# A change to a kernel

A Trainium2 kernel in raw Bass. Each change is traced through the code before it is run; then its result is given, and at the end why.

## The inputs

From the reference program:

~~~python
D_MODEL = 1024
BATCH = 1
SEQ = 256
DEPTH = 2
N_MIXERS = 2
N_RWKV = (DEPTH + N_MIXERS - 1) // N_MIXERS
N_NSA = DEPTH // N_MIXERS
N_VRES = N_RWKV - 1
NORM_EPS = 1e-6
MLP_HIDDEN = 4 * D_MODEL
RWKV_HEAD_DIM = 64
RWKV_HEADS = D_MODEL // RWKV_HEAD_DIM
RWKV_GN_EPS = 64e-5
LORA_DECAY = max(32, int(round(1.8 * D_MODEL ** 0.5 / 32)) * 32)
LORA_ICLR = max(32, int(round(1.8 * D_MODEL ** 0.5 / 32)) * 32)
LORA_VRES = max(32, int(round(1.3 * D_MODEL ** 0.5 / 32)) * 32)
LORA_GATE = max(32, int(round(0.6 * D_MODEL ** 0.8 / 32)) * 32)
NSA_HEAD_DIM = 64
NSA_HEADS = D_MODEL // NSA_HEAD_DIM
NSA_KV_HEADS = NSA_HEADS // 4
NSA_GROUP = NSA_HEADS // NSA_KV_HEADS
CMP_BLOCK = 32
CMP_STRIDE = 16
CMP_HIDDEN = 2 * NSA_HEAD_DIM
SLC_BLOCK = 64
N_SELECT = 16
WINDOW = 512
Q_BLOCK = 64
SEL_BIG = 1e9
NSA_Q_COLS = NSA_HEADS * NSA_HEAD_DIM
NSA_KV_COLS = NSA_KV_HEADS * NSA_HEAD_DIM
NSA_IN_COLS = NSA_Q_COLS + 6 * NSA_KV_COLS + 3 * NSA_HEADS
~~~

The reference program's inputs, by name, type and shape:

~~~text
x: float32 [1, 256, 1024]
mix_norm: float32 [2, 1024]
mlp_norm: float32 [2, 1024]
mlp_w1: float32 [2, 1024, 4096]
mlp_w2: float32 [2, 4096, 1024]
rwkv_mu: float32 [1, 6, 1024]
rwkv_w_in: float32 [1, 1024, 3072]
rwkv_w0: float32 [1, 1024]
rwkv_w1: float32 [1, 1024, 64]
rwkv_w2: float32 [1, 64, 1024]
rwkv_a0: float32 [1, 1024]
rwkv_a1: float32 [1, 1024, 64]
rwkv_a2: float32 [1, 64, 1024]
rwkv_v0: float32 [0, 1024]
rwkv_v1: float32 [0, 1024, 32]
rwkv_v2: float32 [0, 32, 1024]
rwkv_g1: float32 [1, 1024, 160]
rwkv_g2: float32 [1, 160, 1024]
rwkv_k_k: float32 [1, 1024]
rwkv_k_a: float32 [1, 1024]
rwkv_r_k: float32 [1, 16, 64]
rwkv_ln_w: float32 [1, 1024]
rwkv_ln_b: float32 [1, 1024]
rwkv_w_out: float32 [1, 1024, 1024]
nsa_w_in: float32 [1, 1024, 2608]
nsa_cmp_pe: float32 [1, 2, 32, 64]
nsa_cmp_w1: float32 [1, 2, 2048, 128]
nsa_cmp_w2: float32 [1, 2, 128, 64]
nsa_q_norm: float32 [1, 64]
nsa_k_norm: float32 [1, 3, 64]
nsa_w_out: float32 [1, 1024, 1024]
~~~

## The kernel

This version passes the check below. Parts that the changes do not touch are left out, as marked.

~~~python
import math
from contextlib import ExitStack
import concourse.bass as bass
import numpy as np
from concourse import mybir
P = 128
D = 1024
T = 256
FT = D // P
TT = T // P
HID = 4 * D
HT = HID // P
HD = 64
H = D // HD
# ... lines 15 to 20 stand in the diff
CB, CS = 32, 16
NB = T // CS - 1
NQ, NKV = D, HKV * HD
NG = 3 * H
EPS, GN_EPS = 1e-6, 64e-5
# ... lines 26 to 28 left out
FLOOR = -1e25
SLOPES = [2.0 ** (-8.0 * (h + 1) / H) for h in range(H)]
UE = 1024
RING = 4
GW = 256
# ... lines 34 to 53 stand in the diff
    dist = []
    for q in range(TT):
        d = (q * P + i)[:, None] - np.arange((q + 1) * P)[None, :]
        dist.append(np.where(d >= 0, d, FAR))
    cols["dist"] = np.concatenate(dist, 1)
    end = np.arange(16) * CS + CB - 1
    adc = np.empty((P, TT, H, 16))
    for q in range(TT):
        d = (q * P + i)[:, None] - end[None, :]
        d = np.where((d >= 0) & (np.arange(16) < NB)[None, :], d, FAR)
        for h in range(H):
            adc[:, q, h] = -SLOPES[h] * d
    cols["adc"] = adc.reshape(P, -1)
    cols["unit"] = np.eye(P)
    cols["shift"] = np.eye(P, k=1) - np.eye(P)
    cols["last"] = (i[:, None] == P - 1) & (np.arange(2)[None, :] == 0)
    at, off = {}, 0
    for n, v in cols.items():
        at[n] = (off, v.shape[1])
        off += v.shape[1]
    return np.concatenate([np.asarray(v, np.float32) for v in cols.values()], 1), at
# ... lines 75 to 82 stand in the diff
CONST_N = _o
def rwkv_nsa_trunk(nc, t, out):
    f32, r32 = mybir.dt.float32, mybir.dt.float32r
    ALU = mybir.AluOpType
    ACT = mybir.ActivationFunctionType
# ... lines 88 to 91 left out
    def place(name, shape, off=None, dt=f32):
        size = 4 * int(np.prod(shape[1:]))
        if off is None:
            off = base[0]
            base[0] = (off + size + 63) // 64 * 64
        return nc.alloc_sbuf_tensor_at(name, shape, dt, offset=off)
# ... lines 98 to 110 left out
    off = lambda n, b=0: blk + n * BLK + b
# ... lines 112 to 124 left out
    R, K, V = (place(n, [P, FT, T], off(4 + i)) for i, n in enumerate("RKV"))
# ... lines 126 to 139 left out
    sq2 = place("sq2", [P, FT, T], off(15))
    E1 = place("E1", [P, FT, T], off(15))
    E2 = CSm
    E3 = Sg
    kkr = place("kkr", [P, 2, C], misc + 4224)
    AR = place("AR", [P, FT, NCH, 2, C], off(7))
    BK = place("BK", [P, FT, NCH, 2, C], off(9))
# ... lines 147 to 162 stand in the diff
    XS = [place(f"XS{n}", [P, FT // 2, 2, C], misc + 128 + 2048 * n) for n in range(2)]
    STt = [place(f"STt{n}", [P, FT // 2, C], roots + 1024 * n) for n in range(2)]
    ST = [[place(f"ST{n}{b}", [P, FT // 2, C], misc + 4224 + 2048 * n + 1024 * b) for b in range(2)] for n in range(2)]
    spread = place("spread", [P, D], misc + 8320)
# ... lines 167 to 177 left out
    cw2 = place("cw2", [P, 2, 2, HD], off(14))
    gw = place("gw", [P, FT, NG], off(14, 1024))
    perow = place("perow", [2 * CB, 2, HD], off(14, 2560))
# ... lines 181 to 197 left out
    nrq = place("nrq", [P, TT, H], misc + 4224 + 128)
    qsl = place("qsl", [P, TT, 4], misc + 4224 + 256)
    slp = place("slp", [P, 4], misc + 4224 + 384)
    rqT = place("rqT", [H, T], misc + 5248)
    kct = place("kct", [P, 2, T], off(5, 4096))
    vblk = place("vblk", [P, HKV, 4 * HD], off(7))
    Sc = place("Sc", [P, TT, H, 32], off(8))
    PcT = place("PcT", [P, TT, HKV, P], off(8, 4096))
    csm = place("csm", [P, 4, TT, H], off(7, 4096))
# ... lines 207 to 213 left out
    ps = ctx.enter_context(nc.psum_tensor("ps", [P, 8, 512], f32))
    def cc(name, p0=0, p1=P):
        o, w = CONST_AT[name]
        return cst[p0:p1, o:o + w]
# ... lines 218 to 241 left out
    G0, EV0, n, ev = {}, {}, 0, {"act": 0, "dve": 0}
# ... lines 243 to 253 left out
    def sem(name):
        if name not in sems:
            sems[name] = ctx.enter_context(nc.semaphore(name))
        return sems[name]
    with ctx:
# ... lines 259 to 262 left out
        ev_act = sem("ev_act")
# ... lines 264 to 266 left out
        def _(sp):
# ... lines 268 to 271 left out
            def load(u, src):
                s = u % RING if isinstance(u, int) else None
                dst = raw[:, s, :].rearrange("p (k n) -> p k n", n=GW)
                if u >= RING:
                    sp.wait_ge(lo_ready, u - RING + 1)
                sp.dma_start(dst, src).then_inc(raw_in[s], 16)
# ... lines 278 to 299 left out
            def compress_piece(n):
                cs = sem("cmp_in")
                if n == 0:
                    sp.wait_ge(ev_dve, EV0["o0"] + 4)
                if n < 4:
                    a, b = n // 2, n % 2
                    src = t["nsa_cmp_w1"][0].rearrange("b (a l d) m -> a d b l m", a=2, l=CB // 2)[a]
                    sp.dma_start(cw1[64 * a:64 * a + 64, b, :, :], src[:, b, :, :]).then_inc(cs, 16)
# ... lines 308 to 340 left out
        def _(pe):
# ... lines 342 to 401 left out
            def hsel(k):
# ... lines 403 to 466 left out
            quarter_sums(6, lambda k: sq2[:, k, :], range(FT)).then_inc(sem("kk_pe"), 1)
            def between_v(g):
# ... lines 469 to 475 left out
                if g == 2:
                    pe.wait_ge(sem("rk"), 1)
                    pe.wait_ge(sem("kkn_used"), 1)
                    for j in range(4):
                        last = mm(ps[:, 4 + j, :], cc("pair"), t11[:, 2 * j:2 * j + 2, :], start=True, stop=True)
                    last.then_inc(sem("kk_pe"), 1)
            def b_k(c):
                b = 4 + 2 * (c % 2)
                for k in range(FT):
                    last = nc.tensor.transpose(ps[:, b + k // 4, (k % 4) * P:(k % 4 + 1) * P],
                                               BK[:, k, c, :, :], cc("ident"))
                last.then_inc(sem("bkT"), 1)
            def after_v(u):
                if u == 6:
                    pe.wait_ge(sem("bk_ready"), 2)
                    pe.wait_ge(sem("rk_copied"), 1)
# ... lines 492 to 506 stand in the diff
                for n in range(0, 8, 2):
                    k = half * FT // 2 + n // 2
                    if half:
                        pe.wait_ge(sem("g_masked"), n + 2)
                    for c in range(NCH):
                        for e in range(2):
# ... lines 513 to 593 stand in the diff
            def hk(half):
                for k_ in range(FT // 2):
                    for e in range(2):
                        k = half * FT // 2 + k_
                        yield k_, k, e, 2 * k_ + e, slice((2 * k + e) * HD, (2 * k + e + 1) * HD)
            def gn_mean(c):
# ... lines 600 to 603 left out
                mm(ps[:, 6, :], cc("center"), AR[:, :, c, 1, :], start=True, stop=True).then_inc(sem("mean_pe"), 1)
            def gn_var(c):
                pe.wait_ge(sem("y_sq"), c + 1)
                for k in range(FT):
                    last = mm(ps[0:H, 7, 0:C], hsel(k), YQ[:, k, :], start=(k == 0), stop=(k == FT - 1))
# ... lines 609 to 614 left out
            def xs_values(c):
                for half in range(2):
# ... lines 617 to 620 left out
                    for k_, k, e, hd, cols in hk(half):
                        last = mm(ps[at(e), 3 * half, k_ * C:(k_ + 1) * C], Gs[half][:, hd, c, 0:C], UV[:, c, cols],
# ... lines 623 to 625 left out
            def xs_state(c):
                for half in range(2):
                    pe.wait_ge(sem(f"st_ready{half}"), c)
                    for k_, k, e, hd, cols in hk(half):
                        last = mm(ps[at(e), 3 * half, k_ * C:(k_ + 1) * C], AR[at(e), k, c, 0, :],
                                  ST[half][(c - 1) % 2][at(e), k_, :], start=False, stop=True, skip_group_check=True)
# ... lines 632 to 684 left out
            def mlp_pe(n1, n2, hi, lo, x, i_norm):
# ... lines 686 to 692 left out
                with pe.Fori(1, 8) as i:
                    for g in range(2):
                        pe.wait_ge(ev_dve, i * 2 + (EV0[n1] + g - 1))
# ... lines 696 to 698 left out
                done = 0 if n1 == "a1" else 16
                with pe.Fori(0, 2) as i:
                    for g in range(2):
                        pe.wait_ge(ev_dve, i * 2 + (EV0[n2] + g - 1))
                        for j in range(8):
                            if g == 0:
                                pe.wait_ge(sem("hid_ready"), done + 2 * j + 2)
# ... lines 706 to 727 left out
            def between_q(g):
# ... lines 729 to 744 left out
                if g == 2:
                    pe.wait_ge(sem("kd_ready"), 4)
                    pe.wait_ge(sem("hid_rows"), 1)
                    nc.tensor.transpose(ps[:, 7, 0:P], ht[:, :], cc("ident")).then_inc(sem("rows_T"), 1)
# ... lines 749 to 756 left out
            def values(j):
                bank = 6 + j // 2
# ... lines 759 to 796 left out
            def weighted(n):
                j, q, b = items[n]
                g = n // 2
                bank = 6 + g % 2
# ... lines 801 to 820 left out
                    last = nc.tensor.transpose(ps[:, 7, j * P:(j + 1) * P], Sc[:, q, 4 * j:4 * j + 4, :], cc("ident"))
# ... lines 822 to 824 left out
            mm(ps[:, 4, 0:HKV * 16], cc("pair"), gu[:, 0, :], start=True, stop=True).then_inc(sem("nsa_pe"), 1)
# ... lines 826 to 836 left out
                last = nc.tensor.transpose(ps[0:H, 4, q * P:(q + 1) * P], nrq[:, q, :], cc("ident"))
# ... lines 838 to 863 left out
                    last = nc.tensor.transpose(ps[:, 5, q * T + n * P:q * T + (n + 1) * P], kct[:, n, q * P:(q + 1) * P], cc("ident"))
# ... lines 865 to 868 left out
            for n in range(1, len(items)):
# ... lines 870 to 878 left out
                if n == 1:
                    pe.wait_ge(ev_act, EV0["vv"] + 1)
                weighted(n - 1)
                if n == 1:
                    pe.wait_ge(ev_act, EV0["vv"] + 2)
# ... lines 884 to 889 left out
            for q in range(TT):
                for k in range(FT):
                    if q == 0 and k % 2 == 0:
                        pe.wait_ge(ev_dve, EV0["b2"] + k // 2 + 1)
# ... lines 894 to 897 left out
        def _(act):
# ... lines 899 to 906 left out
            def split(u):
# ... lines 908 to 911 left out
                A(whi[:, s, :], raw[:, s, :], ACT.Copy).then_inc(hi_ready, 1)
# ... lines 913 to 915 left out
            def evac8(name, dst, after_first=None):
                for g in range(4):
                    act.wait_ge(unit_used, U0[name] + 2 * g + 2)
                    A(dst[:, 2 * g:2 * g + 2, :], ps[:, 2 * (g % 2):2 * (g % 2) + 2, 0:T], ACT.Copy).then_inc(ev_act, 1)
# ... lines 920 to 931 left out
            def gain_upper(i, name, res, m):
                act.wait_ge(ev_dve, EV0[res] + m + 1)
                for k in (2 * m, 2 * m + 1):
                    A(xh[0][:, k, :], h[:, k, :], ACT.Copy, scale=pv(name, k)).then_inc(sem("xh_part"), 1)
# ... lines 936 to 944 left out
            def upper(x, b, n):
                act.wait_ge(sem("mix_ready"), MIX0[x] + n + 1)
                A(xh[b][:, 2 * n:2 * n + 2, :], mixd[b][:, 2 * n:2 * n + 2, :], ACT.Copy).then_inc(sem("xh_ready"), 1)
# ... lines 948 to 964 left out
            def evac_of(name, dst, g):
                act.wait_ge(unit_used, U0[name] + 2 * g + 2)
                A(dst[:, 2 * g:2 * g + 2, :], ps[:, 2 * (g % 2):2 * (g % 2) + 2, 0:T], ACT.Copy).then_inc(ev_act, 1)
# ... lines 968 to 983 left out
            A(hwa[LD:LD + LI, :], ps[LD:LD + LI, 6, 0:T], ACT.Copy).then_inc(sem("lora_act"), 1)
            ahead(U0["k"] + 1)
            for n in range(4):
                upper("v", 0, n)
# ... lines 988 to 1005 left out
            A(sq2[:, :, :], KK[:, :, :], ACT.Square).then_inc(sem("kksq"), 1)
# ... lines 1007 to 1013 left out
            evac_of("v", V, 0)
            ahead(U0["v"])
            ahead(U0["v"] + 1)
            for g in range(4):
                act.wait_ge(sem("up_pe"), FT + g + 1)
                b = 4 + 2 * (g % 2)
                A(Gt[:, 2 * g:2 * g + 2, :], ps[:, b:b + 2, 0:T], ACT.Copy).then_inc(sem("up_out"), 1)
# ... lines 1021 to 1023 left out
            A(E2[:, :, :], CSm[:, :, :], ACT.Exp, scale=DECAY).then_inc(sem("e2_ready"), 1)
            evac_of("v", V, 1)
            ahead(U0["v"] + 2)
            A(E3[:, :, :], Sg[:, :, :], ACT.Exp, scale=-DECAY).then_inc(sem("e3_ready"), 1)
            ahead(U0["v"] + 3)
# ... lines 1029 to 1061 stand in the diff
                act.wait_ge(sem("mean_pe"), c + 1)
                A(YQ[:, :, :], quarter(ps[:, 6, :]), ACT.Square).then_inc(sem("y_sq"), 1)
                if c:
                    act.wait_ge(sem("y_scaled"), c)
                A(YC[:, :, :], quarter(ps[:, 6, :]), ACT.Copy).then_inc(sem("yc"), 1)
            def gn_sqrt(c):
                act.wait_ge(sem("var_pe"), c + 1)
                A(rst[:, C:2 * C], ps[0:H, 7, 0:C], ACT.Sqrt, bias=tiny[0:H, 1:2], scale=1.0 / HD).then_inc(sem("y_std"), 1)
            def gn_upper(c):
# ... lines 1071 to 1074 left out
                A(yh[:, :, c * C:(c + 1) * C], YF[c % 2][:, :, :], ACT.Copy).then_inc(sem("yh_ready"), 1)
            for c in range(NCH):
                for half in range(2):
# ... lines 1078 to 1080 left out
                    A(XS[half][0:HD, :, 0, :], quarter(ps[0:HD, 3 * half, 0:GW]), ACT.Copy).then_inc(sem(f"x_even{half}"), 1)
# ... lines 1082 to 1084 left out
                A(UV[0:HD, c, 0:512], ps[0:HD, 1, :], ACT.Copy).then_inc(sem("u_sb0"), 1)
# ... lines 1086 to 1088 left out
                for half in range(2):
                    act.wait_ge(sem(f"y_pe{half}"), c + 1)
                    A(AR[:, half * 4:half * 4 + 4, c, 1, :], quarter(ps[:, 3 * half + 2, 0:GW]), ACT.Copy)\
# ... lines 1092 to 1105 left out
            def mlp_act(n1, n2, i_norm, base_, after):
                def split_of(i, gg, j):
# ... lines 1108 to 1110 left out
                    A(whi[:, 2 * gg + j, :], raw[:, 2 * gg + j, :], ACT.Copy).then_inc(hi_ready, 1)
                def square(i, gg):
                    act.wait_ge(ev_dve, i * 2 + (EV0[n1] + gg + 1))
# ... lines 1114 to 1144 left out
            act.wait_ge(ev_dve, EV0["ks"] + 2)
# ... lines 1146 to 1152 left out
            A(qkr[:, 2, :], ps[:, 7, 0:C], ACT.Sqrt, bias=tiny[:, 0:1], scale=1.0 / HD).then_inc(sem("k_root"), 1)
            act.wait_ge(sem("gelu_in"), 1)
            A(gt[:, :], gt[:, :], ACT.Sigmoid, scale=GELU_A).then_inc(sem("gelu_sig"), 1)
            def square_q(half):
                part = slice(4 * half, 4 * half + 4)
                act.wait_ge(ev_dve, EV0["q"] + 2 * half + 2)
# ... lines 1159 to 1161 left out
            for b in range(2):
                for e in range(2):
                    act.wait_ge(sem("kd_ready"), 2 * b + e + 1)
                    own, other = (slice(HD * x, HD * x + HD) for x in (e, 1 - e))
                    view = kd[:, b, :, :].rearrange("p (m a) t -> p m a t", a=2)
                    A(view[other, :, e, :], view[own, :, e, :], ACT.Copy).then_inc(sem("kd_copied"), 1)
# ... lines 1168 to 1174 left out
            for a in range(4):
                o = vblk[32 * a:32 * a + 32, :, a * HD:(a + 1) * HD]
                i_ = ps[32 * a:32 * a + 32, 5, 128:128 + HKV * HD].rearrange("p (j n) -> p j n", n=HD)
                A(o, i_, ACT.Copy).then_inc(sem("vblk_r"), 1)
            act.wait_ge(sem("nsa_pe"), NSA_PE["kc"])
            A(gu[:, 1, :], ps[:, 4, 0:HKV * 16], ACT.Sqrt, bias=tiny[:, 0:1], scale=1.0 / HD).then_inc(sem("kcrs"), 1)
# ... lines 1181 to 1184 left out
            A(rqT[:, :], ps[0:H, 4, 0:T], ACT.Copy, scale=-1.0).then_inc(sem("rqT_ready"), 1)
            def values(b):
# ... lines 1187 to 1190 left out
                A(vt[:, b, 1, :], ps[:, 6 + b, GW:2 * GW], ACT.Copy, scale=ri[:, T + 1:T + 2]).then_inc(ev_act, 1)
            def compressed_copy(q):
                act.wait_ge(sem("nsa_pe"), NSA_PE[f"pct{q}"])
                A(PcT[:, q, :, :].rearrange("p j n -> p (j n)"), ps[:, 7, :], ACT.Copy).then_inc(sem("pct_r"), 1)
# ... lines 1195 to 1206 left out
            def pt_copy(n):
# ... lines 1208 to 1211 left out
                A(PT[:, n % 2, :, 0:q + 1, :].rearrange("p i s t -> p s i t"),
                  ps[:, 4:5 + q, :].rearrange("p s (i t) -> p s i t", t=P), ACT.Copy).then_inc(sem("pt_read"), 1)
            def out_upper(g):
                j, q = g // 2, g % 2
                act.wait_ge(sem("pv_pe"), 2 * g + 2)
                A(xh[1][:, 2 * j:2 * j + 2, q * P:(q + 1) * P], ps[:, 6 + g % 2, 0:2 * P].rearrange("p (m t) -> p m t", t=P),
                  ACT.Copy).then_inc(sem("att_upper"), 1)
            for n in range(len(items) + 2):
# ... lines 1220 to 1223 left out
                if n == 1:
                    act.wait_ge(sem("nsa_pe"), NSA_PE["kct"])
                    A(kct[:, :, :], ps[:, 5, :].rearrange("p (n t) -> p n t", t=T), ACT.Copy).then_inc(sem("kct_copied"), 1)
# ... lines 1227 to 1249 left out
        def _(dve):
# ... lines 1251 to 1267 left out
            v.memset(tiny[:, 3:4], HD * EPS).then_inc(sem("eps_set"), 1)
# ... lines 1269 to 1282 left out
            def lower(x, b, n):
# ... lines 1284 to 1287 left out
            def add_residual(res, g):
                v.tensor_tensor(h[:, 2 * g:2 * g + 2, :], h[:, 2 * g:2 * g + 2, :],
                                ps[:, 2 * (g % 2):2 * (g % 2) + 2, 0:T], ALU.add).then_inc(ev_dve, 1)
# ... lines 1291 to 1355 left out
            dve.wait_ge(ev_act, EV0["k"] + 4)
# ... lines 1357 to 1360 left out
                step(v.tensor_tensor_scan(CSm[:, k, :], cc("chunk"), Sg[:, k, :], 0.0, ALU.mult, ALU.add))
# ... lines 1362 to 1373 left out
            step(v.scalar_tensor_tensor(K[:, :, :], t11[:, :, :], 1.0, K[:, :, :], ALU.add, ALU.mult))
# ... lines 1375 to 1384 left out
            step(v.tensor_tensor(arv(AR, 1), ch(R), ch(E1), ALU.mult))
            step(v.tensor_copy(PC[:, :, :], E1[:, :, :].rearrange("p k (c n) -> p k c n", n=C)[:, :, :, C - 1]))
            dve.wait_ge(sem("e2_ready"), 1)
            step(v.tensor_tensor(arv(BK, 1), ch(K), ch(E2), ALU.mult))
# ... lines 1389 to 1391 left out
            dve.sem_inc(sem("ar_ready"), 1)
# ... lines 1393 to 1400 left out
            v.tensor_tensor(arv(BK, 0), ch(Ai), ch(E2), ALU.mult).then_inc(sem("bk_ready"), 1)
            dve.wait_ge(sem("e3_ready"), 1)
            step(v.scalar_tensor_tensor(arv(AR, 0), ch(KK), -1.0, ch(E3), ALU.mult, ALU.mult))
            settle()
# ... lines 1405 to 1468 stand in the diff
                dve.wait_ge(sem("y_std"), c + 1)
                v.reciprocal(rst[:, 0:C], rst[:, C:2 * C]).then_inc(sem("y_rstd"), 1)
            def gn_scale(c):
                dve.wait_ge(sem("rstd_pe"), c + 1)
# ... lines 1473 to 1478 left out
            for c in range(NCH):
                for half in range(2):
# ... lines 1481 to 1483 left out
                    v.tensor_copy(XS[half][HD:P, :, 1, :], ps[HD:P, 3 * half, 0:GW].rearrange("p (k n) -> p k n", n=C))\
# ... lines 1485 to 1488 left out
                v.tensor_copy(UV[0:HD, c, 512:1024], ps[0:HD, 4, :]).then_inc(sem("u_sb1"), 1)
                if c < NCH - 1:
                    for half in range(2):
                        dve.wait_ge(sem(f"s_pe{half}"), c + 1)
                        s_in = ps[:, 3 * half, 0:GW].rearrange("p (k n) -> p k n", n=C)
                        pc = PC[:, half * 4:half * 4 + 4, c:c + 1].broadcast_to([P, FT // 2, C])
                        if c:
                            step(v.tensor_tensor(STt[half][:, :, :], s_in, ST[half][(c - 1) % 2][:, :, :], ALU.add))
# ... lines 1497 to 1505 left out
            def late(c):
                return YF[c % 2][:, :, :], slice(c * C, (c + 1) * C)
# ... lines 1508 to 1517 left out
            v.tensor_tensor(y, y, t11[:, :, tok], ALU.add).then_inc(sem("y_last"), 1)
# ... lines 1519 to 1529 left out
            v.tensor_tensor(y, y, t11[:, :, tok], ALU.add).then_inc(sem("y_last"), 1)
            late_lower(NCH - 1)
            def residual(name, i, gain, x):
                for g in range(4):
                    dve.wait_ge(unit_used, U0[name] + 2 * g + 2)
                    dve.wait_ge(ev_dve, EV0[name] + g)
# ... lines 1536 to 1548 left out
            def mlp_dve(n1, n2, base_, after):
                def turn(i, gg):
# ... lines 1551 to 1553 left out
                    dve.wait_ge(ev_dve, i * 2 + (EV0[n1] + gg + 1))
# ... lines 1555 to 1565 left out
                for g in range(4):
# ... lines 1567 to 1573 left out
                    dve.wait_ge(ev_dve, EV0[n2] + g)
# ... lines 1575 to 1584 left out
            def scaled(name, g, dst):
                dve.wait_ge(unit_used, U0[name] + 2 * g + 2)
                v.tensor_tensor(dst, ps[:, 2 * (g % 2):2 * (g % 2) + 2, 0:T], normal(2), ALU.mult).then_inc(ev_dve, 1)
# ... lines 1588 to 1605 left out
            dve.wait_ge(ev_dve, EV0["kc"] + 2)
            for b in range(2):
                for j in range(HKV):
                    e, m = j % 2, j // 2
                    for half in range(2):
                        src = kv[HD * e:HD * e + HD, b, m, CS * half:CS * half + CS * NB].rearrange("p (n l) -> p l n", l=CS)
# ... lines 1612 to 1636 left out
            for b in range(2):
                for e in range(2):
                    src = slice(HD * e, HD * e + HD)
# ... lines 1640 to 1732 left out
            def coefficient(n):
                j, q, b = items[n]
                hs = slice(4 * j, 4 * j + 4)
# ... lines 1736 to 1740 left out
            def out_lower(g):
                j, q = g // 2, g % 2
                part = (slice(None), slice(2 * j, 2 * j + 2), slice(q * P, (q + 1) * P))
# ... lines 1744 to 1770 left out
            mlp_dve("b1", "b2", 16, None)
        @block.gpsimd
        def _(pool):
            g = nc.gpsimd
# ... lines 1775 to 1796 stand in the diff
            g.memset(UV[0:HD, :, :], 0.0).then_inc(sem("u_zero"), 1)
            def wide(name):
                return par[:, pcol[name]:pcol[name] + FT].unsqueeze(2).broadcast_to([P, FT, T])
            fold = sem("gate_folded")
            g.tensor_tensor(t11[:, :, :], t11[:, :, :], wide("ln_b"), ALU.add).then_inc(fold, 1)
# ... lines 1802 to 1806 left out
            for c in range(NCH - 2):
                pool.wait_ge(sem("y_scaled"), c + 1)
                tok = slice(c * C, (c + 1) * C)
# ... lines 1810 to 1812 left out
                g.tensor_tensor(y, y, t11[:, :, tok], ALU.add).then_inc(sem("y_gated"), 1)
# ... lines 1814 to 1821 left out
            for n, (q, b) in enumerate([(q, b) for _ in range(HKV) for q in range(TT) for b in range(2)]):
# ... lines 1823 to 1826 left out
                g.tensor_tensor(x, x, cof[:, q, b, 4 * j:4 * j + 4].unsqueeze(2).broadcast_to([P, 4, w]), ALU.mult)\
# ... lines 1828 to 1831 left out
_VECTORS = ["mix_norm", "mlp_norm", "rwkv_mu", "rwkv_w0", "rwkv_a0", "rwkv_k_k", "rwkv_k_a", "rwkv_r_k", "rwkv_ln_w", "rwkv_ln_b"]
_HEAD_VECTORS = ["nsa_q_norm", "nsa_k_norm"]
def kernel(**inputs):
# ... lines 1835 to 1842 left out
    rows = [np.asarray(inputs[name]).reshape(-1, P) for name in _VECTORS]
    rows += [np.tile(np.asarray(inputs[name]).reshape(-1, HD), (1, 2)) for name in _HEAD_VECTORS]
# ... lines 1845 to 1847 left out
    consts, at = constants()
    assert at == CONST_AT and consts.shape[1] == CONST_N
    arrays["in_consts"] = consts
    aps["consts"] = nc.dram_tensor("in_consts", consts.shape, mybir.dt.float32, kind="ExternalInput").ap()
# ... lines 1852 to 1859 left out
~~~

## The check

Each version is built for the chip and then run in the instruction-level simulator with its race detector on. The run must end, and the outputs must be finite and agree with the reference within bounds. A version can fail by a data race, a semaphore race, a deadlock, NaN or inf, wrong values, a read of memory that it has not written, or a refusal by the build. The simulator fills memory that was never written with NaN and refuses most reads of bytes that still belong to an earlier tile.

## Change 1, to the kernel above

~~~diff
--- before.py
+++ after.py
@@ -15,6 +15,7 @@
 C = 64
 NCH = T // C
 SUB = 16
+Q = 32
 LD, LI, LG = 64, 64, 160
 HKV = 4
 GRP = H // HKV
@@ -34,20 +35,20 @@
 def constants():
     i = np.arange(P)
     s = (i % C)[:, None]
-    t = np.arange(C)[None, :]
-    same = (s // SUB) == (t // SUB)
-    same32 = (s // (2 * SUB)) == (t // (2 * SUB))
     tt = np.arange(C)[None, :]
+    r = (i % Q)[:, None]
+    j = np.arange(Q)[None, :]
+    same = (r // SUB) == (j // SUB)
     cols = {
         "ident": np.eye(P),
         "mean": np.full((P, P), 1.0 / D),
         "pair": (i[:, None] // HD) == (i[None, :] // HD),
         "center": np.eye(P) - ((i[:, None] // HD) == (i[None, :] // HD)) / HD,
         "gmask": np.concatenate([s < tt, s <= tt], 1),
-        "lmask16": (s > t) & same,
-        "lmask32": (s > t) & ~same & same32,
-        "lmask64": (s > t) & ~same32,
-        "eye64": s == t,
+        "lmask16": (r > j) & same,
+        "umask16": (r < j) & same,
+        "lmask32": (r > j) & ~same,
+        "eye32": r == j,
         "hsel": np.arange(3 * H - 2)[None, :] == (H - 2 + i // HD)[:, None],
         "chunk": np.broadcast_to(np.arange(T)[None, :] % C != 0, (P, T)),
     }
@@ -75,8 +76,8 @@
 CONST_AT = {}
 CONST_N = 0
 _o = 0
-for _n, _w in (("ident", P), ("mean", P), ("pair", P), ("center", P), ("gmask", 2 * C), ("lmask16", C), ("lmask32", C),
-               ("lmask64", C), ("eye64", C), ("hsel", 3 * H - 2), ("chunk", T),
+for _n, _w in (("ident", P), ("mean", P), ("pair", P), ("center", P), ("gmask", 2 * C), ("lmask16", Q), ("umask16", Q),
+               ("lmask32", Q), ("eye32", Q), ("hsel", 3 * H - 2), ("chunk", T),
                ("dist", P * TT * (TT + 1) // 2), ("adc", TT * H * 16), ("unit", P), ("shift", P), ("last", 2)):
     CONST_AT[_n] = (_o, _w)
     _o += _w
@@ -147,16 +148,17 @@
     UV = place("UV", [P, NCH, D], off(4))
     BKT = place("BKT", [P, NCH, D], off(0))
     Gs = [place(f"Gs{n}", [P, FT, NCH, 2 * C], off([14, 12][n])) for n in range(2)]
-    NP_ = 8
-    NPAIR = FT * NCH // NP_ // 2
-    DP = [place(f"DP{n}", [P, NP_, 2, C], off(12 + n)) for n in range(2)]
-    LT = [place(f"LT{n}", [P, NP_, C], off(12 + n, 4096)) for n in range(2)]
-    E32 = [place(f"E32{n}", [P, NP_, C], off(14 + n)) for n in range(2)]
-    E64 = [place(f"E64{n}", [P, NP_, C], off(14 + n, 4096)) for n in range(2)]
-    INV = {"L": 1, "sq1": 2, "sq2": 3, "add2": 4, "sq3": 5, "add3": 6, "add4": 7, "m32a": 8, "m32b": 9,
-           "m64a": 10, "m64b": 11}
-    NINV, NDVE, NACT, NPOOL = 11, 13, 5, 2
-    Lr = [place(f"Lr{n}", [P, NP_, C], off(6, 2048 * n)) for n in range(2)]
+    NP_ = FT * NCH // 2
+    DP = [place(f"DP{n}", [P, 2, NP_, Q], off(12 + n)) for n in range(2)]
+    LT = [place(f"LT{n}", [P, NP_, Q], off(12 + n, 4096)) for n in range(2)]
+    E32 = [place(f"E32{n}", [P, NP_, Q], off(14 + n)) for n in range(2)]
+    Lr = [place(f"Lr{n}", [P, NP_, Q], off(14 + n, 2048)) for n in range(2)]
+    F64 = [place(f"F64{n}", [P, NP_, Q], off(14 + n, 4096)) for n in range(2)]
+    INV = {"L": 1, "U": 2, "F": 3, "sq1": 4, "sq2": 5, "add2": 6, "sq3": 7, "add3": 8, "add4": 9, "m32a": 10, "m32b": 11,
+           "m64a": 12, "m64b": 13}
+    INV_ACT = {"L": 1, "F": 2, "sq1": 3, "sq2": 4, "m32a": 5, "own": 7, "m64a": 8, "m64b": 9}
+    INV_DVE = {"lower": 1, "upper": 2, "first": 3, "sq1T": 4, "sq2T": 5, "add2": 6, "sq3T": 7, "add3": 8, "add4": 9, "add4T": 10,
+               "m32b": 11, "m32bT": 12, "own": 14, "m64b": 15}
     Rinv = place("Rinv", [P, FT * NCH, C], off(3))
     PC = place("PC", [P, FT, NCH], misc)
     rst = place("rst", [H, 2 * C], off(1, 6144))
@@ -492,15 +494,6 @@
                     b_k(0)
                     b_k(1)
             linear8("v", xh[0], xl[0], "v", between_v, after_unit=after_v)
-            pe.wait_ge(ev_act, EV0["v"] + 4)
-            for q in range(TT):
-                for k in range(FT):
-                    last = nc.tensor.transpose(ps[:, 2 * q + k // 4, (k % 4) * P:(k % 4 + 1) * P],
-                                               V[:, k, q * P:(q + 1) * P], cc("ident"))
-                last.then_inc(sem("vT"), 1)
-            pe.wait_ge(sem("bkt_act"), 1)
-            b_k(2)
-            pe.wait_ge(sem("ar_ready"), 2)
             def at(e):
                 return slice(HD * e, HD * e + HD)
             def g_products(half):
@@ -513,81 +506,98 @@
                             last = mm(ps[:, n + e, c * P:(c + 1) * P], BK[at(e), k, c, :, :], AR[at(e), k, c, :, :],
                                       start=True, stop=True)
                     last.then_inc(sem("g_done"), 1)
-            def inv_bank(s, pair, name):
-                return 4 * s + (NINV * pair + INV[name] - 1) % 4
-            def lower_products(s, pair):
-                p0 = (2 * pair + s) * NP_
-                bank = inv_bank(s, pair, "L")
+            def inv_bank(s, name):
+                return 4 * (1 - s) + (INV[name] + 2 * s - 1) % 4
+            def quad(n):
+                return slice(Q * n, Q * n + Q)
+            def inv_inputs(s, name):
+                bank = inv_bank(s, name)
                 for p in range(NP_):
-                    k, c = (p0 + p) // NCH, p % NCH
+                    k, c = (s * NP_ + p) // NCH, p % NCH
                     for e in range(2):
-                        last = mm(ps[at(e), bank, p * C:(p + 1) * C], AR[at(e), k, c, 0, :], BK[at(e), k, c, 0, :],
-                                  start=True, stop=True)
+                        a, b = AR[at(e), k, c, 0, :], BK[at(e), k, c, 0, :]
+                        if name == "F":
+                            last = mm(ps[quad(2 * e + 1), bank, p * Q:(p + 1) * Q], a[:, quad(1)], b[:, quad(0)], start=True, stop=True)
+                            continue
+                        for r in range(2):
+                            lhs, rhs = (a, b) if name == "L" else (b, a)
+                            last = mm(ps[quad(2 * e + r), bank, p * Q:(p + 1) * Q], lhs[:, quad(r)], rhs[:, quad(r)],
+                                      start=True, stop=True)
                 last.then_inc(sem(f"inv_pe{s}"), 1)
-            def times(s, pair, name, lhs, which):
-                bank = inv_bank(s, pair, name)
+            def times(s, name, lhs, which, moves=((0, 0), (1, 1), (2, 2), (3, 3))):
+                bank = inv_bank(s, name)
                 for p in range(NP_):
-                    for e in range(2):
-                        last = mm(ps[at(e), bank, p * C:(p + 1) * C], lhs[s][at(e), p, :], DP[s][at(e), p, which, :],
+                    for n, m in moves:
+                        last = mm(ps[quad(m), bank, p * Q:(p + 1) * Q], lhs[s][quad(n), p, :], DP[s][quad(n), which, p, :],
                                   start=True, stop=True)
                 last.then_inc(sem(f"inv_pe{s}"), 1)
             def idle_products(bank, count):
                 for n in range(count):
                     mm(ps[:, bank, 0:T], cc("ident"), cc("chunk"), start=True, stop=True)
+            def dve_did(s, name):
+                pe.wait_ge(sem(f"inv_dve{s}"), INV_DVE[name])
+            def act_did(s, name):
+                pe.wait_ge(sem(f"inv_act{s}"), INV_ACT[name])
+            pe.wait_ge(sem("ar_ready"), 2)
+            pe.wait_ge(sem("bkt_act"), 1)
+            pe.wait_ge(sem("bkt_dve"), 1)
+            for name in ("L", "U", "F"):
+                inv_inputs(0, name)
+            pe.wait_ge(ev_act, EV0["v"] + 4)
+            for q in range(TT):
+                for k in range(FT):
+                    last = nc.tensor.transpose(ps[:, 2 * q + k // 4, (k % 4) * P:(k % 4 + 1) * P],
+                                               V[:, k, q * P:(q + 1) * P], cc("ident"))
+                last.then_inc(sem("vT"), 1)
+            dve_did(0, "upper")
+            times(0, "sq1", LT, 0)
+            pe.wait_ge(sem("v_copied"), 2)
+            for k in range(FT):
+                last = nc.tensor.transpose(ps[:, k // 4, (k % 4) * P:(k % 4 + 1) * P], BK[:, k, 2, :, :], cc("ident"))
+            last.then_inc(sem("bkT"), 1)
+            pe.wait_ge(sem("bkt_dve"), 3)
+            inv_inputs(1, "L")
+            inv_inputs(1, "U")
+            pe.wait_ge(sem("bkt_act"), 2)
+            inv_inputs(1, "F")
             both = range(2)
-            for pair in range(NPAIR):
-                def dve_did(s, n):
-                    pe.wait_ge(sem(f"inv_dve{s}"), NDVE * pair + n)
-                def act_did(s, n):
-                    pe.wait_ge(sem(f"inv_act{s}"), NACT * pair + n)
-                def pool_did(s, n):
-                    pe.wait_ge(sem(f"inv_pool{s}"), NPOOL * pair + n)
-                for s in both:
-                    if pair:
-                        act_did(s, 0)
-                    elif s == 0:
-                        pe.wait_ge(sem("v_copied"), 2)
-                    else:
-                        pe.wait_ge(sem("bkt_act"), 2)
-                        pe.wait_ge(sem("bkt_dve"), 3)
-                    lower_products(s, pair)
-                for s in both:
-                    idle_products(inv_bank(s, pair, "sq1"), 4)
-                    dve_did(s, 3)
-                    times(s, pair, "sq1", LT, 0)
-                for s in both:
-                    act_did(s, 2)
-                    dve_did(s, 4)
-                    times(s, pair, "sq2", LT, 0)
-                    times(s, pair, "add2", LT, 1)
-                for s in both:
-                    act_did(s, 3)
-                    dve_did(s, 5)
-                    times(s, pair, "sq3", LT, 0)
-                    dve_did(s, 6)
-                    times(s, pair, "add3", LT, 1)
-                for s in both:
-                    dve_did(s, 8)
-                    times(s, pair, "add4", LT, 1)
-                for s in both:
-                    dve_did(s, 9)
-                    pool_did(s, 1)
-                    times(s, pair, "m32a", E32, 1)
-                for s in both:
-                    act_did(s, 4)
-                    dve_did(s, 10)
-                    times(s, pair, "m32b", LT, 0)
-                for s in both:
-                    dve_did(s, 11)
-                    pool_did(s, 2)
-                    times(s, pair, "m64a", E64, 1)
-                for s in both:
-                    act_did(s, 5)
-                    dve_did(s, 12)
-                    times(s, pair, "m64b", LT, 0)
-            idle_products(inv_bank(0, NPAIR - 1, "m64a"), 5)
-            for s in range(2):
-                pe.wait_ge(sem(f"inv_dve{s}"), NDVE * NPAIR)
+            for s in both:
+                if s:
+                    dve_did(s, "upper")
+                    times(s, "sq1", LT, 0)
+                act_did(s, "sq1")
+                dve_did(s, "sq1T")
+                times(s, "sq2", LT, 0)
+                times(s, "add2", LT, 1)
+            for s in both:
+                act_did(s, "sq2")
+                dve_did(s, "sq2T")
+                times(s, "sq3", LT, 0)
+                dve_did(s, "add2")
+                times(s, "add3", LT, 1)
+            for s in both:
+                dve_did(s, "add3")
+                times(s, "add4", LT, 1)
+            for s in both:
+                dve_did(s, "add4")
+                pe.wait_ge(sem(f"inv_pool{s}"), 1)
+                times(s, "m32a", E32, 1)
+            for s in both:
+                act_did(s, "m32a")
+                dve_did(s, "add4T")
+                times(s, "m32b", LT, 0)
+            for s in both:
+                dve_did(s, "m32b")
+                times(s, "m64a", F64, 1, ((1, 0), (3, 2)))
+            for s in both:
+                act_did(s, "m64a")
+                dve_did(s, "m32bT")
+                times(s, "m64b", LT, 0, ((0, 0), (2, 2)))
+            idle_products(inv_bank(1, "m64a"), 4)
+            for s in both:
+                act_did(s, "m64b")
+                dve_did(s, "m64b")
+            pe.wait_ge(sem("rinv_zero"), 2)
             g_products(0)
             g_products(1)
             pe.wait_ge(sem("u_zero"), 1)
@@ -1029,33 +1039,46 @@
             evac_of("v", V, 2)
             act.wait_ge(sem("kk_pe"), KK_PE["rk_sum"])
             A(t11[:, :, :].rearrange("p (b k) t -> p b (k t)", b=4), ps[:, 4:8, :], ACT.Copy).then_inc(sem("rk_copied"), 1)
-            def bkt_copy(c):
+            def bkt_copy(c, bank):
                 act.wait_ge(sem("bkT"), c + 1)
-                A(BKT[:, c, :].rearrange("p (b n) -> p b n", b=2), ps[:, 4:6, :], ACT.Copy).then_inc(sem("bkt_act"), 1)
+                A(BKT[:, c, :].rearrange("p (b n) -> p b n", b=2), ps[:, bank:bank + 2, :], ACT.Copy).then_inc(sem("bkt_act"), 1)
+            def inv_copy(s, name, dst, rows=slice(0, P)):
+                act.wait_ge(sem(f"inv_pe{s}"), INV[name])
+                bank = 4 * (1 - s) + (INV[name] + 2 * s - 1) % 4
+                A(dst, ps[rows, bank, :].rearrange("p (k n) -> p k n", n=Q), ACT.Copy).then_inc(sem(f"inv_act{s}"), 1)
             act.wait_ge(sem("ar_ready"), 2)
             act.wait_ge(sem("bk_ready"), 2)
-            bkt_copy(0)
+            bkt_copy(0, 4)
             evac_of("v", V, 3)
+            act.wait_ge(sem("inv_dve0"), INV_DVE["lower"])
+            inv_copy(0, "L", Lr[0][:, :, :])
+            inv_copy(0, "F", F64[0][:, :, :])
             act.wait_ge(sem("rk_done"), 1)
             act.wait_ge(sem("vT"), 1)
             for c in range(2):
                 A(UV[HD:P, c, :].rearrange("p (b n) -> p b n", b=2), ps[HD * c:HD * c + HD, 0:2, :],
                   ACT.Copy).then_inc(sem("v_copied"), 1)
-            bkt_copy(2)
-            def inv_copy(s, pair, name, dst):
-                act.wait_ge(sem(f"inv_pe{s}"), NINV * pair + INV[name])
-                bank = 4 * s + (NINV * pair + INV[name] - 1) % 4
-                A(dst, ps[:, bank, :].rearrange("p (k n) -> p k n", n=C), ACT.Copy).then_inc(sem(f"inv_act{s}"), 1)
-            for pair in range(NPAIR):
+            act.wait_ge(sem("inv_dve0"), INV_DVE["first"])
+            inv_copy(0, "sq1", DP[0][:, 0, :, :])
+            bkt_copy(2, 0)
+            act.wait_ge(sem("inv_dve1"), INV_DVE["lower"])
+            inv_copy(1, "L", Lr[1][:, :, :])
+            inv_copy(1, "F", F64[1][:, :, :])
+            act.wait_ge(sem("inv_dve1"), INV_DVE["first"])
+            inv_copy(1, "sq1", DP[1][:, 0, :, :])
+            for name in ("sq2", "m32a"):
                 for s in range(2):
-                    if pair:
-                        act.wait_ge(sem(f"inv_pool{s}"), NPOOL * pair)
-                    else:
-                        act.wait_ge(sem("bonus"), 1)
-                    inv_copy(s, pair, "L", Lr[s][:, :, :])
-                for name in ("sq1", "sq2", "m32a", "m64a"):
-                    for s in range(2):
-                        inv_copy(s, pair, name, DP[s][:, :, 0, :])
+                    inv_copy(s, name, DP[s][:, 0, :, :])
+            for s in range(2):
+                act.wait_ge(sem(f"inv_dve{s}"), INV_DVE["m32b"])
+                pairs_ = slice(s * NP_, (s + 1) * NP_)
+                for e in range(2):
+                    rows = slice(HD * e, HD * e + Q)
+                    A(Rinv[rows, pairs_, 0:Q], DP[s][rows, 1, :, :], ACT.Copy).then_inc(sem(f"inv_act{s}"), 1)
+                inv_copy(s, "m64a", DP[s][:, 0, :, :])
+            for s in range(2):
+                inv_copy(s, "m64b", Rinv[0:Q, s * NP_:(s + 1) * NP_, Q:C], slice(0, Q))
+            act.wait_ge(sem("bonus"), 1)
             def quarter(src):
                 return src.rearrange("p (k n) -> p k n", n=C)
             def gn_square(c):
@@ -1405,64 +1428,71 @@
             dve.sem_inc(sem("ar_ready"), 1)
             dve.wait_ge(sem("bkT"), 2)
             v.tensor_copy(BKT[:, 1, :].rearrange("p (b n) -> p b n", b=2), ps[:, 6:8, :]).then_inc(sem("bkt_dve"), 1)
+            def inv_out(s, name, rows=slice(0, P)):
+                dve.wait_ge(sem(f"inv_pe{s}"), INV[name])
+                bank = 4 * (1 - s) + (INV[name] + 2 * s - 1) % 4
+                return ps[rows, bank, :].rearrange("p (k n) -> p k n", n=Q)
+            def each(name):
+                return cc(name).unsqueeze(1).broadcast_to([P, NP_, Q])
+            def after(s, name):
+                dve.wait_ge(sem(f"inv_dve{s}"), INV_DVE[name])
+            def after_act(s, name):
+                dve.wait_ge(sem(f"inv_act{s}"), INV_ACT[name])
+            def inv_first(s):
+                done, power, prod = sem(f"inv_dve{s}"), DP[s][:, 0, :, :], DP[s][:, 1, :, :]
+                v.tensor_tensor(LT[s][:, :, :], inv_out(s, "L"), each("lmask16"), ALU.mult).then_inc(done, 1)
+                v.tensor_tensor(power, inv_out(s, "U"), each("umask16"), ALU.mult).then_inc(done, 1)
+                after(s, "upper")
+                v.tensor_tensor(prod, power, each("eye32"), ALU.add).then_inc(done, 1)
+            def add_to_product(s, name):
+                v.tensor_tensor(DP[s][:, 1, :, :], DP[s][:, 1, :, :], inv_out(s, name), ALU.add).then_inc(sem(f"inv_dve{s}"), 1)
+            def turn_over(s, src):
+                v.transpose(LT[s][:, :, :], src).then_inc(sem(f"inv_dve{s}"), 1)
+            inv_first(0)
             dve.wait_ge(sem("vT"), 2)
             for n in range(2):
                 v.tensor_copy(UV[HD:P, 2 + n, :].rearrange("p (b n) -> p b n", b=2),
                               ps[HD * n:HD * n + HD, 2:4, :]).then_inc(sem("bkt_dve"), 1)
+            after_act(0, "sq1")
+            turn_over(0, DP[0][:, 0, :, :])
+            inv_first(1)
+            after_act(1, "sq1")
+            turn_over(1, DP[1][:, 0, :, :])
+            for s in range(2):
+                dve.wait_ge(sem(f"inv_pe{s}"), INV["add2"])
+                after_act(s, "sq2")
+                turn_over(s, DP[s][:, 0, :, :])
+                after(s, "first")
+                add_to_product(s, "add2")
+            for s in range(2):
+                dve.wait_ge(sem(f"inv_pe{s}"), INV["add3"])
+                turn_over(s, inv_out(s, "sq3"))
+                after(s, "add2")
+                add_to_product(s, "add3")
+            for s in range(2):
+                after(s, "add3")
+                add_to_product(s, "add4")
+                after(s, "add4")
+                turn_over(s, DP[s][:, 1, :, :])
+            for s in range(2):
+                add_to_product(s, "m32b")
+                after(s, "m32b")
+                turn_over(s, DP[s][:, 1, :, :])
+                for e in range(2):
+                    rows = slice(HD * e + Q, HD * e + 2 * Q)
+                    v.tensor_copy(Rinv[rows, s * NP_:(s + 1) * NP_, Q:C], DP[s][rows, 1, :, :]).then_inc(sem(f"inv_dve{s}"), 1)
+            for s in range(2):
+                rows = slice(HD, HD + Q)
+                v.tensor_copy(Rinv[rows, s * NP_:(s + 1) * NP_, Q:C], inv_out(s, "m64b", rows)).then_inc(sem(f"inv_dve{s}"), 1)
             def mask_g(half):
                 for n in range(8):
                     dve.wait_ge(sem("g_done"), 4 * half + n // 2 + 1)
                     if n == 0 and half == 0:
                         for s in range(2):
-                            dve.wait_ge(sem(f"inv_pool{s}"), NPOOL * NPAIR)
+                            dve.wait_ge(sem(f"inv_pool{s}"), 1)
                     v.tensor_tensor(Gs[half][:, n, :, :], ps[:, n, :].rearrange("p (c n) -> p c n", c=NCH),
                                     cc("gmask").unsqueeze(1).broadcast_to([P, NCH, 2 * C]), ALU.mult)\
                         .then_inc(sem("g_masked"), 1)
-            def inv_out(s, pair, name):
-                dve.wait_ge(sem(f"inv_pe{s}"), NINV * pair + INV[name])
-                bank = 4 * s + (NINV * pair + INV[name] - 1) % 4
-                return ps[:, bank, :].rearrange("p (k n) -> p k n", n=C)
-            for pair in range(NPAIR):
-                def after(s, n):
-                    dve.wait_ge(sem(f"inv_dve{s}"), NDVE * pair + n)
-                def after_act(s, n):
-                    dve.wait_ge(sem(f"inv_act{s}"), NACT * pair + n)
-                def add_to_product(s, dst, name):
-                    v.tensor_tensor(dst, DP[s][:, :, 1, :], inv_out(s, pair, name), ALU.add).then_inc(sem(f"inv_dve{s}"), 1)
-                def turn_over(s, src):
-                    v.transpose(LT[s][:, :, :], src).then_inc(sem(f"inv_dve{s}"), 1)
-                for s in range(2):
-                    done, power, prod = sem(f"inv_dve{s}"), DP[s][:, :, 0, :], DP[s][:, :, 1, :]
-                    after_act(s, 1)
-                    v.tensor_tensor(LT[s][:, :, :], Lr[s][:, :, :], cc("lmask16").unsqueeze(1).broadcast_to([P, NP_, C]),
-                                    ALU.mult).then_inc(done, 1)
-                    after(s, 1)
-                    v.transpose(power, LT[s][:, :, :]).then_inc(done, 1)
-                    after(s, 2)
-                    v.tensor_tensor(prod, power, cc("eye64").unsqueeze(1).broadcast_to([P, NP_, C]), ALU.add).then_inc(done, 1)
-                for s in range(2):
-                    after_act(s, 2)
-                    turn_over(s, DP[s][:, :, 0, :])
-                for s in range(2):
-                    after_act(s, 3)
-                    dve.wait_ge(sem(f"inv_pe{s}"), NINV * pair + INV["add2"])
-                    turn_over(s, DP[s][:, :, 0, :])
-                    add_to_product(s, DP[s][:, :, 1, :], "add2")
-                for s in range(2):
-                    dve.wait_ge(sem(f"inv_pe{s}"), NINV * pair + INV["add3"])
-                    turn_over(s, inv_out(s, pair, "sq3"))
-                    add_to_product(s, DP[s][:, :, 1, :], "add3")
-                for s in range(2):
-                    add_to_product(s, DP[s][:, :, 1, :], "add4")
-                    after(s, 9)
-                    turn_over(s, DP[s][:, :, 1, :])
-                for s in range(2):
-                    add_to_product(s, DP[s][:, :, 1, :], "m32b")
-                    after(s, 11)
-                    turn_over(s, DP[s][:, :, 1, :])
-                for s in range(2):
-                    p0 = (2 * pair + s) * NP_
-                    add_to_product(s, Rinv[:, p0:p0 + NP_, :], "m64b")
             mask_g(0)
             mask_g(1)
             def gn_rstd(c):
@@ -1775,22 +1805,19 @@
             g.memset(lup_g1[:, :], 0.0).then_inc(sem("g_zero"), 1)
             g.memset(hg1[:, :], 0.0).then_inc(sem("g_zero"), 1)
             pool.wait_ge(sem("bk_ready"), 2)
+            pool.wait_ge(sem("ar_ready"), 2)
+            for e in range(2):
+                g.memset(Rinv[HD * e + Q:HD * e + 2 * Q, :, 0:Q], 0.0).then_inc(sem("rinv_zero"), 1)
+            pool.wait_ge(sem("rinv_zero"), 2)
             pool.wait_ge(sem("rk_copied"), 1)
             pool.wait_ge(ev_act, EV0["v"] + 4)
             g.tensor_tensor(t11[:, :, :], t11[:, :, :], V[:, :, :], ALU.mult).then_inc(sem("bonus"), 1)
             pool.wait_ge(sem("bonus"), 1)
-            pool.wait_ge(sem("ar_ready"), 2)
-            for pair in range(NPAIR):
-                for s in range(2):
-                    pool.wait_ge(sem(f"inv_act{s}"), NACT * pair + 1)
-                    if pair:
-                        pool.wait_ge(sem(f"inv_pe{s}"), NINV * pair)
-                    for dst, name in ((E32[s], "lmask32"), (E64[s], "lmask64")):
-                        g.tensor_tensor(dst[:, :, :], Lr[s][:, :, :], cc(name).unsqueeze(1).broadcast_to([P, NP_, C]), ALU.mult)\
-                            .then_inc(sem(f"inv_pool{s}"), 1)
+            for s in range(2):
+                pool.wait_ge(sem(f"inv_act{s}"), INV_ACT["L"])
+                g.tensor_tensor(E32[s][:, :, :], Lr[s][:, :, :], cc("lmask32").unsqueeze(1).broadcast_to([P, NP_, Q]), ALU.mult)\
+                    .then_inc(sem(f"inv_pool{s}"), 1)
             pool.wait_ge(sem("rk_done"), 1)
-            for s in range(2):
-                pool.wait_ge(sem(f"inv_pool{s}"), NPOOL * NPAIR)
             for half in range(2):
                 g.memset(XS[half][:, :, :, :], 0.0).then_inc(sem("zeroed"), 1)
             pool.wait_ge(sem("zeroed"), 2)
~~~

### Trace

1. Hunks in order.
 - Constants: `Q = 32`; masks become 32 wide (`lmask16`, `umask16`, `lmask32`, `eye32`), and the `CONST_AT` widths follow.
 - Buffers: `NP_` = 16. `DP`, `LT`, `E32`, `Lr`, `F64` sit in blocks 12 to 15, and `Lr` leaves block 6. There are new `INV`, `INV_ACT` and `INV_DVE` counts.
 - PE: 32-quadrant products, new banks, `vT` and chunk 2 of `BKT` interleaved, `rinv_zero` waited.
 - ACT: `Lr`, `F64`, powers, parts of `Rinv`; the `bonus` wait moves to the end.
 - DVE: masks, transposes, sums, parts of `Rinv`.
 - Pool: zeroes a quarter of `Rinv`, one `E32` product per stream, earlier `ar_ready` wait.

2. Constants. The order of `cols` is gmask, lmask16, umask16, lmask32, eye32, hsel, chunk, and `CONST_AT` lists the same. Each new entry is [128, 32], so `assert at == CONST_AT` holds. The removed `t` has no reader left in the function, all of which is printed.

3. Space. `DP` is 2·16·32·4 = 4096 bytes and `LT` 2048 at +4096. `E32`, `Lr`, `F64` are 2048 each at 0, 2048, 4096. A [P, FT, T] block is 8192 bytes, so all fit. `Gs[0]` (16384 bytes) later covers blocks 14 and 15, and `Gs[1]` covers 12 and 13.

4. Algebra. `inv_inputs` "L" gives aᵀb per quadrant, "U" the transpose. `sq1` is LTᵀ·U = U². The DVE transpose works on 32×32 blocks, as the Trainium skill states, and each pair is now exactly such a block. `add2`, `add3`, `add4` add U²·P, U⁴·P, U⁸·P, which reaches U¹⁵, enough for 16×16. `m32a`/`m32b` give P + P·E32ᵀ·P. `m64a` with moves (1,0),(3,2) gives U12·inv1 in quads 0 and 2; `m64b` multiplies by inv0. The result is the upper-right block of the 64×64 inverse.

5. Banks. Stream 0: L 4, U 5, F 6, sq1 7, sq2 4, add2 5, sq3 6, add3 7, add4 4, m32a 5, m32b 6, m64a 7, m64b 4. Stream 1: L 2, U 3, F 0, sq1 1, sq2 2, add2 3, sq3 0, add3 1, add4 2, m32a 3, m32b 0, m64a 1, m64b 2. ACT and DVE use the same formula.

6. First use of these banks. `b_k(0)` left data in 4,5 and `b_k(1)` in 6,7. PE waits `bkt_act` 1 and `bkt_dve` 1. `vT` fills 0 to 3 after `EV0["v"] + 4`. Chunk 2 enters 0,1 after `v_copied` 2. Stream 1 L,U enter 2,3 after `bkt_dve` 3, and F enters 0 after `bkt_act` 2. All are ordered.

7. Reuse. sq2 needs the L readers gone: DVE count 1 and ACT count 1, while PE has waited ACT 3 and DVE 4. sq3 needs the F copy (ACT 2), and PE waited ACT 4. add4 needs the sq2 copy, same wait. m32a needs DVE add2 (6), and PE waited 9. m32b follows sq3T (7), m64a follows add3 (8), m64b follows add4 (9). Stream 1 has the same chain.

8. F writes only quads 1 and 3, yet `inv_copy(0, "F", F64[0][:, :, :])` reads 128 partitions. Is unwritten PSUM read? Bank 6 holds full-height `b_k(1)` transposes, bank 0 those of chunk 2. The extra rows are finite, and `m64a` takes only quads 1 and 3. The `m64a` copy also reads unwritten quads, but add3 wrote all four of banks 7 and 1 before.

9. Counts. ACT: L 1, F 2, sq1 3, sq2 4, m32a 5, two diagonal copies to 7, m64a 8, m64b 9, as `INV_ACT`. DVE: 1 to 3 in `inv_first`, then 4, 5, 6, 7, 8, 9, 10, 11, 12, two copies to 14, m64b 15, as `INV_DVE`. Each semaphore has one incrementing engine.

10. SBUF hazards. ACT's sq1 copy overwrites `DP[s][:, 0]`; PE's read is done (inv_pe 4) and DVE's is closed by `INV_DVE["first"]`. LT is overwritten at sq2T only after inv_pe 6, at sq3T after 8, at add4T after 9, at m32bT after 11. The product is changed only after the PE product that reads it. ACT's m32a overwrite of the power follows DVE's transpose through PE's wait on add4. Same-engine reads on DVE carry `after(...)` waits, which is needed because DRAIN is no visibility fence.

11. Bank sharing at the end. ACT reads m64b rows 0:32 and DVE rows 64:96 of one bank, with no mutual order. Is this a collision? The Trainium skill's PSUM page measures different quadrants of one bank as clean, so this closes unless a checker counts whole banks.

12. Row tiles. Products of four row tiles enter one bank. The same page names collisions of row tiles in one bank × quadrant; within one product each row tile here has its own quadrants, so none meet there. Starts 0/32/64/96 are legal tile positions.

13. `Rinv` cover. Pool zeroes rows 32:64 and 96:128, cols 0:32. ACT fills rows 0:32 and 64:96 cols 0:32, and 0:32 cols 32:64. DVE fills 32:64 and 96:128 cols 32:64, and 64:96 cols 32:64. Complete; PE waits ACT 9, DVE 15 and `rinv_zero` 2.

14. Pool's early zeroing of block 3 waits `bk_ready` 2 and `ar_ready` 2, so DVE's readers are done. PE's V product is not ordered with it; whether block 3 holds its operand stands in lines left out.

15. Removed waits. The `bonus` wait protected V from `Lr` in block 6; `Lr` moved, and ACT still waits before the norm code. XS's zeroing now follows `inv_act1` ≥ 1, which already follows PE's V product. `Lr[0]` into block 14 follows `inv_dve0` 1, after E1 and the other DVE reads. `mask_g` over block 14 waits `inv_pool` 1, and PE's waits cover F64, DP and LT.

16. Deadlock. DVE `inv_first(1)` needs stream 1 inputs from PE, which need `bkt_dve` 3, already issued before it. ACT's chunk-2 copy follows sq1(0), which PE issues before chunk 2. PE's sq1(1) needs only `upper`. Pool's E32 follows `bonus`, reachable after V. `idle_products` uses bank 1 after ACT's m64a was waited. No cycle.

17. No fault follows from the printed lines. The riskiest new access is Pool's early zeroing of `Rinv`; `pool.wait_ge(sem("ar_ready"), 2)` closes it against DVE, while older tenants of block 3 stay unseen. A pass is expected.

Verdict before the run: it passes the check (chance of passing: 77 in 100).

### Result

The version passed the check. It also gave the right result on a Trainium2 chip.

## Why change 1 passed

A near version failed with a data race:

~~~text
RaceCondition: Single-core race (core 0)
WRITE(DP0_99) without proper synchronization with prior op READ(DP0_99) which is DVE instruction #131, but this WRITE is only synchronized with DVE instructions through #130.
Prior Instruction I-7661 : DVE TensorTensor wait:S[inv_dve0]>=2 out=[dt.float32@DP0_99_set+512:[[1024, 128], [1, 512]]] in=[dt.float32@DP0_99_set:[[1024, 128], [1, 512]], dt.float32@cst_53_set+736:[[1966, 128], [0, 16], [1, 32]]] op=AluOpType.add  update:S[inv_dve0]++1
[cut]
~~~

From that version to this one:

~~~diff
--- before.py
+++ after.py
@@ -1059,4 +1059,5 @@
                 A(UV[HD:P, c, :].rearrange("p (b n) -> p b n", b=2), ps[HD * c:HD * c + HD, 0:2, :],
                   ACT.Copy).then_inc(sem("v_copied"), 1)
+            act.wait_ge(sem("inv_dve0"), INV_DVE["first"])
             inv_copy(0, "sq1", DP[0][:, 0, :, :])
             bkt_copy(2, 0)
@@ -1064,4 +1065,5 @@
             inv_copy(1, "L", Lr[1][:, :, :])
             inv_copy(1, "F", F64[1][:, :, :])
+            act.wait_ge(sem("inv_dve1"), INV_DVE["first"])
             inv_copy(1, "sq1", DP[1][:, 0, :, :])
             for name in ("sq2", "m32a"):
~~~

The easiest place to break is the reuse of `DP[s][:, 0, :, :]`. In `inv_first`, DVE writes the power (count 2), then reads it in `v.tensor_tensor(prod, power, each("eye32"), ALU.add)` (count 3). PE starts `sq1` after only `dve_did(0, "upper")`, so `inv_pe0` reaching 4 carries DVE's progress through count 2. ACT then overwrites the power with `inv_copy(0, "sq1", DP[0][:, 0, :, :])`.

`act.wait_ge(sem("inv_dve0"), INV_DVE["first"])` waits for 3 and so holds ACT until the add has read it; the `inv_dve1` line does the same for stream 1.

The near version lacked both lines. Its message names I-7661, a DVE TensorTensor add that waits `inv_dve0` >= 2, reads `DP0_99` from its start and writes at +512: the `prod` add. The later WRITE was ordered only through DVE #130, one short of #131. The writer's record is cut; it is likely ACT's `sq1` copy. Stream 1 alone was not run.

The rule, from code and message: a wait orders only what its signaller had itself done or waited for, and PE never waited for the add.

The trace in hindsight. The forecast was right. Step 10 decided it: DVE's read "is closed by `INV_DVE["first"]`", the very wait the near version lacked. Step 17 nevertheless names Pool's zeroing of `Rinv` as the riskiest access.

Step 15 is false in placing E1: "`Lr[0]` into block 14 follows `inv_dve0` 1, after E1". `E1` is at `off(15)`, the block of `Lr[1]` and `F64[1]`, whose copies wait for `inv_dve1` 1. The recounted banks, counts and sizes in the other steps agree with the code.

Step 14 rested on left-out lines about older tenants of block 3, and step 3 took the block size as 8192 with `BLK` unprinted. The pass settles step 11's doubt for this checker; the chip's right result agrees with the quadrant rule.

To carry over. To carry over, as a rule: when a copy overwrites a buffer after a product signals, list every reader of that buffer outside the product's engine and check that the waits or explicit drains of the product's engine up to the product, or of the copy's engine up to the copy, cover each one; a product whose engine has waited only for the write leaves a later reader open unless such a wait or drain of the copy's engine covers it.
